# A change to a kernel

A Trainium2 kernel in Tile for eight cores. Each change is traced through the code before it is run; then its result is given, and at the end why.

## The inputs

From the reference program:

~~~python
D_MODEL = 1024
BATCH = 1
SEQ = 512
DEPTH = 2
N_MIXERS = 2
N_A_LAYERS = (DEPTH + 1) // 2
N_B_LAYERS = DEPTH // 2
CONV_KERNEL = 31
POOL_WINDOWS = (2, 4, 8, 16)
N_POOL_GROUPS = len(POOL_WINDOWS)
POOL_GROUP_DIM = D_MODEL // N_POOL_GROUPS
D_FF = ((8 * D_MODEL // 3 + 127) // 128) * 128
FFN_CONV_KERNEL = 3
RMS_EPS = 1e-6
LN_EPS = 1e-5
kernel_name = "hybrid_conformerconv_msnpool_convffn"
_drawn_inputs = setup_float32
def setup_float32(seed: int = 0) -> dict:
    key = jax.random.key(0)
    ks = jax.random.split(key, 24)
    f32 = jnp.float32
    D, G, Cg = D_MODEL, N_POOL_GROUPS, POOL_GROUP_DIM
    nrm = lambda k, shape, sc: jax.random.normal(k, shape, f32) * sc
    gain = lambda k, shape: 1.0 + 0.05 * jax.random.normal(k, shape, f32)
    return {
        "x": jax.random.normal(ks[0], (BATCH, SEQ, D), f32),
        "norm_mix": gain(ks[1], (DEPTH, D)),
        "norm_ffn": gain(ks[2], (DEPTH, D)),
        "conv_w_pw1": nrm(ks[3], (N_A_LAYERS, D, 2 * D), D ** -0.5),
        "conv_b_pw1": nrm(ks[4], (N_A_LAYERS, 2 * D), 0.02),
        "conv_w_dw": nrm(ks[5], (N_A_LAYERS, CONV_KERNEL, D), CONV_KERNEL ** -0.5),
        "conv_b_dw": nrm(ks[6], (N_A_LAYERS, D), 0.02),
        "conv_ln_g": gain(ks[7], (N_A_LAYERS, D)),
        "conv_ln_b": nrm(ks[8], (N_A_LAYERS, D), 0.02),
        "conv_w_pw2": nrm(ks[9], (N_A_LAYERS, D, D), D ** -0.5),
        "conv_b_pw2": nrm(ks[10], (N_A_LAYERS, D), 0.02),
        "pool_w": nrm(ks[11], (N_B_LAYERS, G, Cg, Cg), Cg ** -0.5),
        "pool_b": nrm(ks[12], (N_B_LAYERS, D), 0.02),
        "pool_scale": gain(ks[13], (N_B_LAYERS, D)),
        "ffn_w_up": nrm(ks[14], (DEPTH, D, 2 * D_FF), D ** -0.5),
        "ffn_w_dw": nrm(ks[15], (DEPTH, FFN_CONV_KERNEL, D_FF), FFN_CONV_KERNEL ** -0.5),
        "ffn_b_dw": nrm(ks[16], (DEPTH, D_FF), 0.02),
        "ffn_w_down": nrm(ks[17], (DEPTH, D_FF, D), D_FF ** -0.5),
        "final_norm": gain(ks[18], (D,)),
    }
def setup_float32(seed=0):
    import zlib
    import numpy as np
    out = dict(_drawn_inputs(seed))
    spreads = {}
    factors = {'conv_b_pw1': 4.253,
     'conv_ln_b': 5.035,
     'conv_b_pw2': 3.193,
     'pool_b': 4.289,
     'ffn_b_dw': 4.644}
    for name, (base, spread) in spreads.items():
        noise = np.random.default_rng([zlib.crc32(name.encode()), seed]).standard_normal(out[name].shape)
        drawn = base * np.exp(spread * noise) if base else spread * noise
        out[name] = __import__('jax').numpy.asarray(drawn.astype(out[name].dtype))
    for name, factor in factors.items():
        out[name] = (out[name] * factor).astype(out[name].dtype)
    return out
def setup_inputs():
    return {k: jnp.asarray(v).astype(jnp.bfloat16) for k, v in setup_float32(0).items()}
~~~

## The kernel

This version passes the check below.

~~~python
from concourse import mybir
import concourse.bass as bass
import ml_dtypes
import numpy as np
BF = mybir.dt.bfloat16
F32 = mybir.dt.float32
I32 = mybir.dt.int32
ALU = mybir.AluOpType
ACT = mybir.ActivationFunctionType
NCH = 2
D = 1024
S = 512
P = 128
KT = 8
FFC = 352
MT = [(0, 128), (128, 128), (256, 96)]
TW = S // NCH
TS = TW // 8
HALO = 16
RMS_EPS = 1e-6
LN_EPS = 1e-5
WINS = (2, 4, 8, 16)
ALL = ("core_a", "core_b", "hbm")
def input_shard_spec():
    return {
        "conv_w_dw": (None, None, ALL),
        "conv_b_dw": (None, ALL),
        "ffn_w_dw": (None, None, ALL),
        "ffn_b_dw": (None, ALL),
        "ffn_w_down": (None, ALL, None),
    }
def kernel(tc, ins, outs):
    nc = tc.nc
    out = outs[0]
    x = ins["x"]
    TT, TSC, STT = nc.vector.tensor_tensor, nc.vector.tensor_scalar, nc.vector.scalar_tensor_tensor
    MM = nc.tensor.matmul
    with (
        tc.manual_schedule(),
        tc.sbuf_pool(name="w", bufs=1) as wp,
        tc.sbuf_pool(name="a", bufs=1) as ap_,
        tc.sbuf_pool(name="t", bufs=2) as tp,
        tc.psum_pool(name="pu", bufs=3) as pu,
        tc.psum_pool(name="pd", bufs=2) as pd,
        tc.psum_pool(name="pc", bufs=1) as pc,
    ):
        NX = S // P
        xt = [wp.tile([P, D], BF, name=f"xt{j}") for j in range(NX)]
        for j in range(2):
            nc.sync.dma_start(out=xt[j][:], in_=x[0, j * P:(j + 1) * P, :])
        pa = wp.tile([P, P], BF, name="pa")
        nc.vector.memset(pa[:], 0.0)
        nc.scalar.dma_start(out=pa[0:16, :], in_=ins["norm_mix"].rearrange("l (k p) -> (l k) p", p=P))
        nc.scalar.dma_start(out=pa[16:47, :], in_=ins["conv_w_dw"][0])
        nc.scalar.dma_start(out=pa[47:48, :], in_=ins["conv_b_dw"][0:1, :])
        ident = wp.tile([P, P], BF, name="ident")
        nc.gpsimd.memset(ident[:], 1.0)
        nc.gpsimd.affine_select(out=ident[:], in_=ident[:], compare_op=ALU.is_equal, fill=0.0, base=0,
                                pattern=[[-1, P]], channel_multiplier=1)
        ones = wp.tile([P, P], BF, name="ones")
        nc.vector.memset(ones[:], 1.0 / D)
        half = wp.tile([P, P], F32, name="half")
        nc.vector.memset(half[:], 0.5)
        pb = wp.tile([P, P], BF, name="pb")
        nc.vector.memset(pb[:], 0.0)
        tiny = wp.tile([P, 1], F32, name="tiny")
        nc.vector.memset(tiny[:], 0.0)
        nc.scalar.activation(tiny[:], tiny[:], ACT.Tanh)
        eps = {}
        for e in (RMS_EPS, LN_EPS):
            hi = float(np.float32(e).astype(ml_dtypes.bfloat16))
            t = wp.tile([2, P], BF, name=f"eps{len(eps)}")
            nc.vector.memset(t[:], e - hi)
            nc.vector.memset(t[0:1, :], hi)
            eps[e] = t
        one2 = wp.tile([2, P], BF, name="one2")
        nc.vector.memset(one2[:], 1.0)
        pid = nc.partition_id()
        SYNC = mybir.DependencyInfo(mybir.DependencyClass.Sync, mybir.DependencyReason.DATA)
        w1 = wp.tile([P, KT, 2, P], BF, name="w1")
        for h in (1, 0):
            nc.sync.dma_start(
                out=w1[:, :, h, :],
                in_=ins["conv_w_pw1"][0, :, bass.ds(pid * P + h * D, P)].rearrange("(k p) e -> p k e", p=P))
        for j in range(2, NX):
            nc.sync.dma_start(out=xt[j][:], in_=x[0, j * P:(j + 1) * P, :])
        nc.sync.dma_start(out=pb[0:2, :], in_=ins["conv_b_pw1"][0].rearrange("(h e) -> h e", h=2)[:, bass.ds(pid * P, P)])
        r8 = lambda n: ins[n].rearrange("l (k p) -> (l k) p", p=P)
        for i, n in enumerate(["conv_ln_g", "conv_ln_b"]):
            nc.scalar.dma_start(out=pb[8 + 8 * i:16 + 8 * i, :], in_=r8(n))
        nc.scalar.dma_start(out=pb[24:40, :], in_=r8("norm_ffn"))
        fw = ins["ffn_w_dw"]
        fb = ins["ffn_b_dw"]
        for m, (m0, mw) in enumerate(MT):
            nc.scalar.dma_start(out=pb[64 + 8 * m:70 + 8 * m, 0:mw], in_=fw[:, :, m0:m0 + mw].rearrange("l t f -> (l t) f"))
            nc.scalar.dma_start(out=pb[70 + 8 * m:72 + 8 * m, 0:mw], in_=fb[:, m0:m0 + mw])
        b2r = wp.tile([1, D], BF, name="b2r")
        nc.scalar.dma_start(out=b2r[:], in_=ins["conv_b_pw2"][0:1, :])
        plr = wp.tile([1, D], BF, name="plr")
        nc.scalar.dma_start(out=plr[:], in_=ins["pool_b"][0:1, :])
        w2 = wp.tile([P, KT, D], BF, name="w2")
        wup = [wp.tile([P, KT, 2, FFC], BF, name="wup0"), w2[:, :, 0:2 * FFC].rearrange("p k (h f) -> p k h f", h=2)]
        wdn = [wp.tile([P, 3, D], BF, name=f"wdn{l}") for l in range(2)]
        pw = wp.tile([P, 4, 2, 256], BF, name="pw")
        npw = wp.tile([P, 4, 2, 256], BF, name="npw")
        plsb = wp.tile([P, D], BF, name="plsb")
        gfb = wp.tile([P, 256], BF, name="gfb")
        queue = []
        def big(out_, in_):
            d = nc.sync.dma_start(out=out_, in_=in_)
            if len(queue) >= 2:
                tc.add_manual_dep(d.ins, queue[-2].ins.name, SYNC, reason="two weight loads in flight")
            queue.append(d)
        def load_w2():
            for i in range(4):
                big(w2[:, 2 * i:2 * i + 2, :], ins["conv_w_pw2"][0, 256 * i:256 * (i + 1), :].rearrange("(k p) e -> p k e", p=P))
        def load_up(l):
            for i in range(2):
                for h in range(2):
                    big(wup[l][:, 4 * i:4 * i + 4, h, :],
                        ins["ffn_w_up"][l, 512 * i:512 * (i + 1), bass.ds(pid * FFC + h * 2816, FFC)].rearrange("(k p) f -> p k f", p=P))
        def load_dn(l):
            big(wdn[l][:, 0:2, :], ins["ffn_w_down"][l, 0:256, :].rearrange("(k p) e -> p k e", p=P))
            big(wdn[l][0:96, 2, :], ins["ffn_w_down"][l, 256:352, :])
        def load_pool():
            big(pw[:], ins["pool_w"][0].rearrange("g (k p) e -> p g k e", p=P))
            big(plsb[:], ins["pool_scale"][0:1, :].partition_broadcast(P))
            for q in range(4):
                big(gfb[q * TS:(q + 1) * TS, :], ins["final_norm"][q * 256:(q + 1) * 256].unsqueeze(0).partition_broadcast(TS))
        load_w2()
        load_up(0)
        load_dn(0)
        load_pool()
        AB = [pc.tile([P, 512], F32, name=f"A{c}") for c in range(NCH)]
        def params(src, name):
            ps = pd.tile([P, P], BF, name="dn")
            nc.tensor.transpose(ps[:], src[:], ident[:])
            o = wp.tile([P, P], F32, name=name)
            nc.vector.tensor_copy(o[:], ps[:])
            return o
        prA = params(pa, "prA")
        gmix = [prA[:, 0:8], prA[:, 8:16]]
        wdw = prA[:, 16:47]
        bdw = prA[:, 47:48]
        diag = wp.tile([P, 31, P], BF, name="diag")
        def diags(k0, k1):
            nc.gpsimd.affine_select(out=diag[:, k0:k1, :], in_=wdw[:, k0:k1].unsqueeze(2).to_broadcast([P, k1 - k0, P]),
                                    compare_op=ALU.is_equal, fill=0.0, base=0,
                                    pattern=[[0, k1 - k0], [-1, P]], channel_multiplier=1)
        def bc(col, w):
            return col.unsqueeze(2).to_broadcast([P, KT, w])
        def bk(row, w, k=KT):
            return row.unsqueeze(1).to_broadcast([P, k, w])
        def sums(c, w):
            return AB[c][:, 0:KT * w].rearrange("p (k t) -> p k t", k=KT)
        def meansq(sq, w, e=None):
            ps = pc.tile([P, w], F32, name="ms")[:]
            if e:
                MM(ps, eps[e][:], one2[:, 0:w], start=True, stop=False)
            for k in range(KT):
                MM(ps, ones[:], sq[:, k, :], start=(k == 0 and not e), stop=(k == KT - 1))
            return ps
        def rsqrt(v, w):
            y = tp.tile([P, w], F32, name="ry")
            a = tp.tile([P, w], F32, name="ra")
            b = tp.tile([P, w], F32, name="rb")
            yield TSC(y[:].bitcast(I32), v.bitcast(I32), -0.5, float(0x5F3759DF), ALU.mult, ALU.add)
            yield TT(a[:], y[:], y[:], ALU.mult)
            yield TT(a[:], a[:], v, ALU.mult)
            yield TSC(b[:], a[:], 0.375, -1.25, ALU.mult, ALU.add)
            yield TT(b[:], b[:], a[:], ALU.mult)
            yield STT(y[:], b[:], 1.875, y[:], ALU.add, ALU.mult)
            return y
        def drain(gen):
            while True:
                try:
                    next(gen)
                except StopIteration as e:
                    return e.value
        XT = [ap_.tile([P, KT, TW], BF, name=f"XT{c}") for c in range(NCH)]
        ss = [wp.tile([P, 2], F32, name=f"ss{c}") for c in range(NCH)]
        sqd = wp.tile([P, D], BF, name="sqd")
        def xpose(c):
            for i in range(2):
                j = 2 * c + i
                ps = pd.tile([P, KT, P], BF, name="dn")
                for k in range(KT):
                    nc.tensor.transpose(ps[:, k, :], xt[j][:, k * P:(k + 1) * P], ident[:])
                nc.scalar.activation(sqd[:], xt[j][:], ACT.Square, scale=1.0 / 32, accum_out=ss[c][:, i:i + 1])
                nc.vector.tensor_copy(XT[c][:, :, i * P:(i + 1) * P], ps[:])
                yield 0.9, 0
            TSC(ss[c][:], ss[c][:], RMS_EPS, None, ALU.add)
        def rhalf(c, rs):
            dr = tp.tile([P, 2, P], F32, name="dr")
            ps = pd.tile([P, TW], F32, name="dn")[:]
            for i in range(2):
                TSC(dr[:, i, :], ident[:], rs[:, i:i + 1], None, ALU.mult)
            for i in range(2):
                MM(ps[:, i * P:(i + 1) * P], half[:], dr[:, i, :], start=True, stop=True)
            return ps
        diags(0, 8)
        xpg = xpose(0)
        for _ in xpg:
            pass
        steps = rsqrt(ss[0][:], 2)
        rs0 = None
        for k in range(KT):
            if k < 4:
                nc.gpsimd.tensor_scalar(w1[:, k + 4, 1, :], w1[:, k + 4, 1, :], gmix[0][:, k + 4:k + 5], None, ALU.mult)
                TSC(w1[:, k, 1, :], w1[:, k, 1, :], gmix[0][:, k:k + 1], None, ALU.mult)
            if rs0 is None:
                try:
                    next(steps)
                except StopIteration as e:
                    rs0 = e.value
        rh0 = rhalf(0, rs0)
        for k in range(KT):
            TSC(w1[:, k, 0, :], w1[:, k, 0, :], gmix[0][:, k:k + 1], None, ALU.mult)
        for k0 in (8, 16, 24):
            diags(k0, min(k0 + 8, 31))
        ub = ap_.tile([P, 30 + S], BF, name="ub")
        nc.vector.memset(ub[:, 0:30], 0.0)
        prB = params(pb, "prB")
        lng, lnb = [prB[:, 8 + 8 * i:16 + 8 * i] for i in range(2)]
        gffn = [prB[:, 24:32], prB[:, 32:40]]
        fdw = [[[prB[:, 64 + 8 * m + 3 * l + t:65 + 8 * m + 3 * l + t] for t in range(3)] for m in range(3)] for l in range(2)]
        fdb = [[prB[:, 70 + 8 * m + l:71 + 8 * m + l] for m in range(3)] for l in range(2)]
        b1h = wp.tile([P, 2], F32, name="b1h")
        TSC(b1h[:], prB[:, 0:2], 0.5, None, ALU.mult)
        ict = wp.tile([P, 4, 2, 2 * TS], F32, name="ict")
        for g, w in enumerate(WINS):
            nc.gpsimd.memset(ict[:, g, :, :], 1.0 / w)
            for t in range(w - 1):
                nc.gpsimd.memset(ict[:, g, :, t:t + 1], 1.0 / (t + 1))
        ic0 = ap_.tile([P, 4, 2, TS], F32, name="ic0")
        ics = [ic0[:], ict[:, :, :, TS:]]
        acts = [ap_.tile([P, 3, 2 + S], BF, name=f"act{l}") for l in range(2)]
        for l in range(2):
            nc.gpsimd.memset(acts[l][:, :, 0:2], 0.0)
        SND = [ap_.tile([P, 9, KT, TS], BF, name=f"snd{c}") for c in range(NCH)]
        nc.gpsimd.memset(SND[0][:, 0, :, :], 0.0)
        NPC = 2
        MPP = KT // NPC
        U = [ap_.tile([P, 8, TS], BF, name=f"U_{c}") for c in range(NCH)]
        H1 = [[ap_.tile([P, 8, KT, TS], BF, name=f"H1_{l}_{c}") for c in range(NCH)] for l in range(2)]
        RCV = [[[ap_.tile([P, 8, MPP, TS], BF, name=f"rcv{l}_{c}_{q}") for q in range(NPC)]
                for c in range(NCH)] for l in range(2)]
        RCH = [[ap_.tile([P, 8, MPP, HALO], BF, name=f"rch{c}_{q}") for q in range(NPC)] for c in range(NCH)]
        XH = [ap_.tile([P, 9, KT, HALO], BF, name=f"xh_{c}") for c in range(NCH)]
        Y = [ap_.tile([P, 8, 256], BF, name=f"Y_{c}") for c in range(NCH)]
        allb = [t[:] for t in U + XH + H1[0] + H1[1] + Y] + [t[:] for l in RCV for c in l for t in c] + [t[:] for c in RCH for t in c]
        nsem = NCH * (1 + 1 + 1 + 2 * NPC + 1 + NPC + 1)
        with tc.collective(replica_groups=[list(range(8))], shared_outs=allb, sems=nsem) as cc:
            sems = list(cc.sems)
            def send(dst, src, **kw):
                s = sems.pop()
                inc = cc.remote_dma_broadcast_einops(dst, src, remote_sem=s, **kw)
                cc.wait_inc(s, inc, acquire=[dst])
            def allgather(dst, h):
                send(dst[:].rearrange("p r k t -> p r (k t)"), h[:].rearrange("p k t -> p (k t)"), repeat="R p f -> S p R f")
            done = set()
            def until(flag):
                while flag not in done:
                    yield 0, 0.1
            xown = [ap_.tile([P, KT, TS], BF, name=f"xown{c}") for c in range(NCH)]
            hi = {(1, c): ap_.tile([P, KT, HALO + TS], BF, name=f"x1h{c}") for c in range(NCH)}
            lo = {}
            for c in range(NCH):
                for i in (2, 3):
                    hi[i, c] = ap_.tile([P, KT, TS], BF, name=f"x{i}h{c}")
                for i in (1, 2, 3):
                    lo[i, c] = ap_.tile([P, KT, TS], BF, name=f"x{i}l{c}")
            def split(i, c, src):
                h = hi[i, c][:, :, HALO:] if i == 1 else hi[i, c][:]
                nc.scalar.copy(h, src)
                TT(lo[i, c][:], src, h, ALU.subtract)
            def norm(c, src, w, gain, name):
                sq = tp.tile([P, KT, w], BF, name="sq")
                nc.scalar.activation(sq[:], src, ACT.Square)
                hg = tp.tile([P, KT, w], F32, name="hg")
                TT(hg[:], src, bc(gain, w), ALU.mult)
                yield 0, 0.5
                ps = meansq(sq, w, RMS_EPS)
                yield 0.3, 0.2
                y = drain(rsqrt(ps, w))
                h = tp.tile([P, KT, w], BF, name=name)
                TT(h[:], hg[:], bk(y[:], w), ALU.mult)
                yield 0, 1.7
                return h
            def conv_a(c):
                if c:
                    yield 0, 3.0
                    yield from xpose(c)
                    rs = drain(rsqrt(ss[c][:], 2))
                    rh = rhalf(c, rs)
                    yield 0.5, 0
                else:
                    rh = rh0
                sw = {}
                for h in (1, 0):
                    pp = pu.tile([P, TW], F32, name="up")[:]
                    for k in range(KT):
                        MM(pp, w1[:, k, h, :], XT[c][:, k, :], start=(k == 0), stop=(k == KT - 1))
                    sw[h] = tp.tile([P, TW], F32, name=f"sw{h}")
                    nc.scalar.copy(sw[h][:], pp)
                    TT(sw[h][:], sw[h][:], rh, ALU.mult)
                    if h:
                        th = tp.tile([P, TW], F32, name="th")
                        nc.scalar.activation(th[:], sw[1][:], ACT.Tanh, bias=b1h[:, 1:2])
                        nc.gpsimd.tensor_scalar(th[:], th[:], 1.0, None, ALU.add)
                    yield 1.05, 0
                o = c * TW
                STT(ub[:, 30 + o:30 + o + TW], sw[0][:], b1h[:, 0:1], th[:], ALU.add, ALU.mult)
                nc.gpsimd.tensor_copy(xown[c][:], XT[c][:, :, bass.ds(pid * TS, TS)])
                if c == 0:
                    nc.gpsimd.tensor_copy(ic0[:], ict[:, :, :, bass.ds((pid + 7) // 8 * TS, TS)])
                yield 0, 1.3
                pv = pu.tile([P, TW], F32, name="up")[:]
                for k in range(31):
                    MM(pv, diag[:, k, :], ub[:, o + k:o + k + TW], start=(k == 0), stop=(k == 30))
                    if k % 8 == 7:
                        yield 1.05, 0
                v = tp.tile([P, TW], BF, name="v")
                nc.scalar.activation(v[:], pv, ACT.Identity, bias=bdw)
                done.add(("conv", c))
                yield 0.9, 0.4
                send(U[c][:], v[:].rearrange("p (s t) -> p s t", s=8), rearrange="R p S t -> S p R t")
            def conv_b(c):
                yield 0, 1.3
                u = U[c]
                mean = meansq(u, TS)
                yield 0.25, 0.2
                dl = tp.tile([P, KT, TS], F32, name="dl")
                TT(dl[:], u[:], bk(mean, TS), ALU.subtract)
                po = sums(c, TS)
                MM(po, ident[:], xown[c][:], start=True, stop=False)
                for m in range(KT):
                    MM(po[:, m, :], b2r[0:1, m * P:(m + 1) * P], one2[0:1, 0:TS], start=False, stop=False)
                yield 0.35, 0.2
                sq = tp.tile([P, KT, TS], BF, name="sq")
                nc.scalar.activation(sq[:], dl[:], ACT.Square)
                TT(dl[:], dl[:], bc(lng, TS), ALU.mult)
                yield 0, 0.45
                ps = meansq(sq, TS, LN_EPS)
                yield 0.3, 0.2
                r = drain(rsqrt(ps, TS))
                TT(dl[:], dl[:], bk(r[:], TS), ALU.mult)
                TT(dl[:], dl[:], bc(lnb, TS), ALU.add)
                yield 0, 2.1
                vv = tp.tile([P, KT, TS], BF, name="vv")
                nc.scalar.activation(vv[:], dl[:], ACT.Silu)
                yield 0, 0.4
                for m in range(KT):
                    for k in range(KT):
                        MM(po[:, m, :], w2[:, k, m * P:(m + 1) * P], vv[:, k, :], start=False, stop=(m == KT - 1 and k == KT - 1))
                yield 1.75, 0.1
                h = yield from norm(c, po, TS, gffn[0], "h")
                allgather(H1[0][c], h)
                split(1, c, po)
                yield 0, 0.8
                send(XH[c][:, 1:9, :, :].rearrange("p r k t -> p r (k t)"), hi[1, c][:, :, TS:], repeat="R p k t -> S p R (k t)")
                if c == 0:
                    nc.gpsimd.memset(XH[c][:, 0, :, :], 0.0)
                else:
                    yield from until(("xh", 0))
                    nc.gpsimd.tensor_copy(XH[c][:, 0, :, :], XH[c - 1][:, 8, :, :])
                nc.gpsimd.tensor_copy(hi[1, c][:, :, 0:HALO], XH[c][:, bass.ds(pid, 1), :, :].squeeze(1))
                done.add(("xh", c))
                if c == NCH - 1:
                    load_up(1)
                    load_dn(1)
                    for g in range(4):
                        for k in range(2):
                            nc.gpsimd.tensor_tensor(pw[:, g, k, :], pw[:, g, k, :], plsb[:, g * 256:(g + 1) * 256], ALU.mult)
                    nc.gpsimd.tensor_scalar(npw[:], pw[:], -1.0, None, ALU.mult)
                    nc.gpsimd.tensor_tensor(sbf[:], plr[:], plsb[0:1, :], ALU.mult)
                    nc.gpsimd.tensor_copy(sbh[:], sbf[:])
                    nc.gpsimd.tensor_tensor(sbl[:], sbf[:], sbh[:], ALU.subtract)
                yield 0, 1.4
            sbf = wp.tile([1, D], F32, name="sbf")
            sbh = wp.tile([1, D], BF, name="sbh")
            sbl = wp.tile([1, D], BF, name="sbl")
            def ffn(l, c):
                if c:
                    yield from until(("up", l, c - 1))
                H = H1[l][c]
                act = acts[l]
                hid = tp.tile([P, 3, TW], BF, name="hid")
                o = 2 + c * TW
                for m, (m0, mw) in enumerate(MT):
                    pA = pu.tile([P, TW], F32, name="up")
                    pG = pu.tile([P, TW], F32, name="up")
                    for k in range(KT):
                        MM(pA[0:mw, :], wup[l][:, k, 0, m0:m0 + mw], H[:, :, k, :], start=(k == 0), stop=(k == KT - 1))
                    yield 1.05, 0
                    nc.scalar.activation(act[0:mw, m, o:o + TW], pA[0:mw, :], ACT.Identity)
                    t0 = tp.tile([P, TW], F32, name="t0")
                    nc.scalar.activation(t0[0:mw, :], pA[0:mw, :], ACT.Identity, bias=fdb[l][m][0:mw], scale=fdw[l][m][2][0:mw])
                    STT(t0[0:mw, :], act[0:mw, m, o - 1:o - 1 + TW], fdw[l][m][1][0:mw], t0[0:mw, :], ALU.mult, ALU.add)
                    STT(t0[0:mw, :], act[0:mw, m, o - 2:o - 2 + TW], fdw[l][m][0][0:mw], t0[0:mw, :], ALU.mult, ALU.add)
                    for k in range(KT):
                        MM(pG[0:mw, :], wup[l][:, k, 1, m0:m0 + mw], H[:, :, k, :], start=(k == 0), stop=(k == KT - 1))
                    yield 1.05, 0
                    sg = tp.tile([P, TW], F32, name="sg")
                    nc.scalar.activation(sg[0:mw, :], t0[0:mw, :], ACT.Silu)
                    TT(hid[0:mw, m, :], pG[0:mw, :], sg[0:mw, :], ALU.mult)
                done.add(("up", l, c))
                if l and c == 0:
                    yield from until(("snd", 1))
                snd = SND[c]
                if l == 0 and c:
                    yield from until(("snd", 0))
                    nc.gpsimd.tensor_copy(snd[:, 0, :, HALO:], SND[c - 1][:, 8, :, HALO:])
                pq = {}
                def down(i, ks):
                    if i not in pq:
                        pq[i] = pd.tile([P, 2, TW], F32, name="dn")
                    for j in range(2):
                        for k in ks:
                            mw = MT[k][1]
                            MM(pq[i][:, j, :], wdn[l][0:mw, k, (2 * i + j) * P:(2 * i + j + 1) * P], hid[0:mw, k, :],
                               start=(k == 0 and j == 0), stop=(k == 2 and j == 1))
                down(0, (0, 1))
                down(1, (0, 1))
                yield 1.05, 0.2
                for i in range(4):
                    down(i, (2,) if i < 2 else (0, 1, 2))
                    dst = snd[:, 1:9, 2 * i:2 * i + 2, :]
                    src = pq[i][:].rearrange("p m (s t) -> p s m t", s=8)
                    if i % 2 == 0:
                        nc.scalar.copy(dst, src)
                    else:
                        nc.scalar.copy(dst[:, :, 0, :], src[:, :, 0, :])
                        nc.vector.tensor_copy(dst[:, :, 1, :], src[:, :, 1, :])
                    yield (0.27, 0) if i < 2 else (0.8, 0)
                    if i % 2:
                        q = i // 2
                        ms = slice(q * MPP, (q + 1) * MPP)
                        if i == 3:
                            yield 0, 0.4
                        send(RCV[l][c][q][:], snd[:, 1:9, ms, :], rearrange="R p S m w -> S p R m w")
                        if l == 0:
                            sh = tp.tile([P, 8, MPP, HALO], BF, name="sh")
                            nc.gpsimd.tensor_copy(sh[:], snd[:, 0:8, ms, HALO:])
                            send(RCH[c][q][:], sh[:], rearrange="R p S m w -> S p R m w")
                if l == 0:
                    done.add(("snd", c))
            def reduce(l, c):
                W = TS + (HALO if l == 0 else 0)
                A = sums(c, W)
                i = 1 if l == 0 else 3
                MM(A, ident[:], hi[i, c][:], start=True, stop=False)
                MM(A[:, :, W - TS:], ident[:], lo[i, c][:], start=False, stop=False)
                yield 0.35, 1.2
                for q in range(NPC):
                    ks = slice(q * MPP, (q + 1) * MPP)
                    for r in range(8):
                        MM(A[:, ks, W - TS:], ident[:], RCV[l][c][q][:, r, :, :], start=False, stop=(l == 1 and q == NPC - 1 and r == 7))
                    yield 0.5, 0
                if l == 0:
                    for q in range(NPC):
                        ks = slice(q * MPP, (q + 1) * MPP)
                        for r in range(8):
                            MM(A[:, ks, 0:HALO], ident[:], RCH[c][q][:, r, :, :], start=False, stop=(q == NPC - 1 and r == 7))
                    yield 0.5, 0
                return A
            def pool_mix(c):
                yield from until(("xh", c))
                A = yield from reduce(0, c)
                hp = yield from norm(c, A, TS + HALO, gmix[1], "hp")
                split(2, c, A[:, :, HALO:])
                Sm = pu.tile([P, KT, TS], F32, name="up")[:]
                for g, w in enumerate(WINS):
                    for j in range(w):
                        MM(Sm[:, 2 * g:2 * g + 2, :], ident[:], hp[:, 2 * g:2 * g + 2, HALO - j:HALO - j + TS],
                           start=(g == 0 and j == 0), stop=(g == 3 and j == w - 1))
                pin = tp.tile([P, KT, TS], BF, name="pin")
                TT(pin[:].rearrange("p (g k) t -> p g k t", k=2), Sm.rearrange("p (g k) t -> p g k t", k=2), ics[c], ALU.mult)
                po = sums(c, TS)
                MM(po, ident[:], hi[2, c][:], start=True, stop=False)
                MM(po, ident[:], lo[2, c][:], start=False, stop=False)
                pwv = lambda t, m, k: t[:, m // 2, k, (m % 2) * P:(m % 2 + 1) * P]
                for m in range(KT):
                    MM(po[:, m, :], sbh[0:1, m * P:(m + 1) * P], one2[0:1, 0:TS], start=False, stop=False)
                    MM(po[:, m, :], sbl[0:1, m * P:(m + 1) * P], one2[0:1, 0:TS], start=False, stop=False)
                    for k in range(2):
                        MM(po[:, m, :], pwv(npw, m, k), hp[:, m // 2 * 2 + k, HALO:], start=False, stop=False)
                yield 1.9, 0.1
                for m in range(KT):
                    for k in range(2):
                        MM(po[:, m, :], pwv(pw, m, k), pin[:, m // 2 * 2 + k, :], start=False, stop=(m == KT - 1 and k == 1))
                yield 0.45, 0.1
                h = yield from norm(c, po, TS, gffn[1], "h")
                allgather(H1[1][c], h)
                split(3, c, po)
                yield 0, 2.1
            def final(c):
                A = yield from reduce(1, c)
                sq = tp.tile([P, KT, TS], BF, name="sq")
                nc.scalar.activation(sq[:], A, ACT.Square)
                xf = tp.tile([P, KT, TS], BF, name="xf")
                nc.vector.tensor_copy(xf[:], A)
                yield 0, 0.5
                ps = pc.tile([P, 1], F32, name="ms")[:]
                MM(ps, one2[:], eps[RMS_EPS][:, 0:1], start=True, stop=False)
                for k in range(KT):
                    for q in range(4):
                        MM(ps[q * TS:(q + 1) * TS, :], sq[:, k, :], ones[:, 0:1], start=False, stop=(k == KT - 1))
                pt = pu.tile([P, 2, P], BF, name="up")
                for k in range(KT):
                    q = k // 2
                    nc.tensor.transpose(pt[q * TS:(q + 1) * TS, k % 2, :], xf[:, k, :], ident[:])
                yield 0.6, 0
                r = drain(rsqrt(ps, 1))
                yt = tp.tile([P, 256], BF, name="yt")
                STT(yt[:], pt[:].rearrange("t k p -> t (k p)"), r[:], gfb[:], ALU.mult, ALU.mult)
                yield 0, 1.6
                send(Y[c][:], yt[:], repeat="R t d -> S t R d")
                yield 0, 2.0
                for q in range(4):
                    eng = nc.sync if q % 2 == 0 else nc.scalar
                    eng.dma_start(
                        out=out[0, c * TW:(c + 1) * TW, q * 256:(q + 1) * 256].rearrange("(r t) d -> t r d", r=8),
                        in_=Y[c][q * TS:(q + 1) * TS, :, :])
            def chain(c):
                yield from conv_a(c)
                yield from conv_b(c)
                yield from ffn(0, c)
                yield from pool_mix(c)
                yield from ffn(1, c)
                yield from final(c)
            live = [[0.0, c, chain(c)] for c in range(NCH)]
            t = 0.0
            while live:
                ready = [g for g in live if g[0] <= t + 1e-9]
                if not ready:
                    t = min(g[0] for g in live)
                    continue
                g = min(ready, key=lambda g: g[1])
                try:
                    cost, lat = next(g[2])
                    t += cost
                    g[0] = t + lat
                except StopIteration:
                    live.remove(g)
~~~

## The check

Each version is built for the chip and then run in the instruction-level simulator with its race detector on. The run must end, and the outputs must be finite and agree with the reference within bounds. A version can fail by a data race, a semaphore race, a deadlock, NaN or inf, wrong values, a read of memory that it has not written, or a refusal by the build. The simulator fills memory that was never written with NaN and refuses most reads of bytes that still belong to an earlier tile. Tile gives a tile its slot at its first write; tiles of one tag take their slots in the order in which the code first writes them, while other ready work may be reordered; a deadlock over slots is found when the kernel is built.

## Change 1, to the kernel above

~~~diff
--- before.py
+++ after.py
@@ -68,13 +68,16 @@
         nc.scalar.activation(tiny[:], tiny[:], ACT.Tanh)
         eps = {}
         for e in (RMS_EPS, LN_EPS):
-            hi = float(np.float32(e).astype(ml_dtypes.bfloat16))
-            t = wp.tile([2, P], BF, name=f"eps{len(eps)}")
-            nc.vector.memset(t[:], e - hi)
-            nc.vector.memset(t[0:1, :], hi)
+            b = np.float32(8 * e).astype(ml_dtypes.bfloat16)
+            if float(b) > 8 * e:
+                b = np.nextafter(b, ml_dtypes.bfloat16(0))
+            a = np.nextafter(b, ml_dtypes.bfloat16(1))
+            n = int(round(P * (8 * e - float(b)) / (float(a) - float(b))))
+            t = wp.tile([P, 64], BF, name=f"eps{len(eps)}")
+            nc.gpsimd.memset(t[:], float(b))
+            if n:
+                nc.gpsimd.memset(t[0:n, :], float(a))
             eps[e] = t
-        one2 = wp.tile([2, P], BF, name="one2")
-        nc.vector.memset(one2[:], 1.0)
         pid = nc.partition_id()
         SYNC = mybir.DependencyInfo(mybir.DependencyClass.Sync, mybir.DependencyReason.DATA)
         w1 = wp.tile([P, KT, 2, P], BF, name="w1")
@@ -94,10 +97,8 @@
         for m, (m0, mw) in enumerate(MT):
             nc.scalar.dma_start(out=pb[64 + 8 * m:70 + 8 * m, 0:mw], in_=fw[:, :, m0:m0 + mw].rearrange("l t f -> (l t) f"))
             nc.scalar.dma_start(out=pb[70 + 8 * m:72 + 8 * m, 0:mw], in_=fb[:, m0:m0 + mw])
-        b2r = wp.tile([1, D], BF, name="b2r")
-        nc.scalar.dma_start(out=b2r[:], in_=ins["conv_b_pw2"][0:1, :])
-        plr = wp.tile([1, D], BF, name="plr")
-        nc.scalar.dma_start(out=plr[:], in_=ins["pool_b"][0:1, :])
+        for i, n in enumerate(["conv_b_pw2", "pool_b", "pool_scale"]):
+            nc.scalar.dma_start(out=pb[40 + 8 * i:48 + 8 * i, :], in_=r8(n))
         w2 = wp.tile([P, KT, D], BF, name="w2")
         wup = [wp.tile([P, KT, 2, FFC], BF, name="wup0"), w2[:, :, 0:2 * FFC].rearrange("p k (h f) -> p k h f", h=2)]
         wdn = [wp.tile([P, 3, D], BF, name=f"wdn{l}") for l in range(2)]
@@ -153,10 +154,15 @@
             return row.unsqueeze(1).to_broadcast([P, k, w])
         def sums(c, w):
             return AB[c][:, 0:KT * w].rearrange("p (k t) -> p k t", k=KT)
+        MS = pc.tile([P, 8, 64], F32, name="ms")
+        slots = []
+        def stat(w):
+            slots.append(w)
+            return MS[:, len(slots) % 8, 0:w]
         def meansq(sq, w, e=None):
-            ps = pc.tile([P, w], F32, name="ms")[:]
+            ps = stat(w)
             if e:
-                MM(ps, eps[e][:], one2[:, 0:w], start=True, stop=False)
+                MM(ps, ones[:], eps[e][:, 0:w], start=True, stop=False)
             for k in range(KT):
                 MM(ps, ones[:], sq[:, k, :], start=(k == 0 and not e), stop=(k == KT - 1))
             return ps
@@ -213,7 +219,6 @@
                     next(steps)
                 except StopIteration as e:
                     rs0 = e.value
-        rh0 = rhalf(0, rs0)
         for k in range(KT):
             TSC(w1[:, k, 0, :], w1[:, k, 0, :], gmix[0][:, k:k + 1], None, ALU.mult)
         for k0 in (8, 16, 24):
@@ -225,6 +230,14 @@
         gffn = [prB[:, 24:32], prB[:, 32:40]]
         fdw = [[[prB[:, 64 + 8 * m + 3 * l + t:65 + 8 * m + 3 * l + t] for t in range(3)] for m in range(3)] for l in range(2)]
         fdb = [[prB[:, 70 + 8 * m + l:71 + 8 * m + l] for m in range(3)] for l in range(2)]
+        b2h = wp.tile([P, KT], BF, name="b2h")
+        nc.vector.tensor_copy(b2h[:], prB[:, 40:48])
+        sbf = wp.tile([P, KT], F32, name="sbf")
+        TT(sbf[:], prB[:, 48:56], prB[:, 56:64], ALU.mult)
+        sbh = wp.tile([P, KT], BF, name="sbh")
+        nc.vector.tensor_copy(sbh[:], sbf[:])
+        sbl = wp.tile([P, KT], BF, name="sbl")
+        TT(sbl[:], sbf[:], sbh[:], ALU.subtract)
         b1h = wp.tile([P, 2], F32, name="b1h")
         TSC(b1h[:], prB[:, 0:2], 0.5, None, ALU.mult)
         ict = wp.tile([P, 4, 2, 2 * TS], F32, name="ict")
@@ -289,18 +302,20 @@
                 return h
             def conv_a(c):
                 if c:
-                    yield 0, 3.0
+                    yield 0, 2.0
                     yield from xpose(c)
+                    yield 0, 1.0
                     rs = drain(rsqrt(ss[c][:], 2))
-                    rh = rhalf(c, rs)
-                    yield 0.5, 0
+                    yield 0, 1.0
                 else:
-                    rh = rh0
+                    rs = rs0
                 sw = {}
                 for h in (1, 0):
                     pp = pu.tile([P, TW], F32, name="up")[:]
                     for k in range(KT):
                         MM(pp, w1[:, k, h, :], XT[c][:, k, :], start=(k == 0), stop=(k == KT - 1))
+                    if h:
+                        rh = rhalf(c, rs)
                     sw[h] = tp.tile([P, TW], F32, name=f"sw{h}")
                     nc.scalar.copy(sw[h][:], pp)
                     TT(sw[h][:], sw[h][:], rh, ALU.mult)
@@ -334,8 +349,7 @@
                 TT(dl[:], u[:], bk(mean, TS), ALU.subtract)
                 po = sums(c, TS)
                 MM(po, ident[:], xown[c][:], start=True, stop=False)
-                for m in range(KT):
-                    MM(po[:, m, :], b2r[0:1, m * P:(m + 1) * P], one2[0:1, 0:TS], start=False, stop=False)
+                MM(po, ident[:], bc(b2h[:], TS), start=False, stop=False)
                 yield 0.35, 0.2
                 sq = tp.tile([P, KT, TS], BF, name="sq")
                 nc.scalar.activation(sq[:], dl[:], ACT.Square)
@@ -369,17 +383,13 @@
                 if c == NCH - 1:
                     load_up(1)
                     load_dn(1)
-                    for g in range(4):
-                        for k in range(2):
-                            nc.gpsimd.tensor_tensor(pw[:, g, k, :], pw[:, g, k, :], plsb[:, g * 256:(g + 1) * 256], ALU.mult)
-                    nc.gpsimd.tensor_scalar(npw[:], pw[:], -1.0, None, ALU.mult)
-                    nc.gpsimd.tensor_tensor(sbf[:], plr[:], plsb[0:1, :], ALU.mult)
-                    nc.gpsimd.tensor_copy(sbh[:], sbf[:])
-                    nc.gpsimd.tensor_tensor(sbl[:], sbf[:], sbh[:], ALU.subtract)
                 yield 0, 1.4
-            sbf = wp.tile([1, D], F32, name="sbf")
-            sbh = wp.tile([1, D], BF, name="sbh")
-            sbl = wp.tile([1, D], BF, name="sbl")
+            def fold_pool():
+                yield 0, 27.0
+                for k in range(2):
+                    TT(pw[:, :, k, :], pw[:, :, k, :], plsb[:].rearrange("p (g e) -> p g e", g=4), ALU.mult)
+                    yield 0, 2.0
+                TSC(npw[:], pw[:], -1.0, None, ALU.mult)
             def ffn(l, c):
                 if c:
                     yield from until(("up", l, c - 1))
@@ -387,22 +397,27 @@
                 act = acts[l]
                 hid = tp.tile([P, 3, TW], BF, name="hid")
                 o = 2 + c * TW
+                def up(m, h):
+                    m0, mw = MT[m]
+                    pp = pu.tile([P, TW], F32, name="up")
+                    for k in range(KT):
+                        MM(pp[0:mw, :], wup[l][:, k, h, m0:m0 + mw], H[:, :, k, :], start=(k == 0), stop=(k == KT - 1))
+                    return pp
+                sgs = []
                 for m, (m0, mw) in enumerate(MT):
-                    pA = pu.tile([P, TW], F32, name="up")
-                    pG = pu.tile([P, TW], F32, name="up")
-                    for k in range(KT):
-                        MM(pA[0:mw, :], wup[l][:, k, 0, m0:m0 + mw], H[:, :, k, :], start=(k == 0), stop=(k == KT - 1))
+                    pA = up(m, 0)
                     yield 1.05, 0
                     nc.scalar.activation(act[0:mw, m, o:o + TW], pA[0:mw, :], ACT.Identity)
-                    t0 = tp.tile([P, TW], F32, name="t0")
+                    t0 = tp.tile([P, TW], F32, name=f"t0{m}")
                     nc.scalar.activation(t0[0:mw, :], pA[0:mw, :], ACT.Identity, bias=fdb[l][m][0:mw], scale=fdw[l][m][2][0:mw])
                     STT(t0[0:mw, :], act[0:mw, m, o - 1:o - 1 + TW], fdw[l][m][1][0:mw], t0[0:mw, :], ALU.mult, ALU.add)
                     STT(t0[0:mw, :], act[0:mw, m, o - 2:o - 2 + TW], fdw[l][m][0][0:mw], t0[0:mw, :], ALU.mult, ALU.add)
-                    for k in range(KT):
-                        MM(pG[0:mw, :], wup[l][:, k, 1, m0:m0 + mw], H[:, :, k, :], start=(k == 0), stop=(k == KT - 1))
+                    sgs.append((t0, tp.tile([P, TW], F32, name=f"sg{m}")))
+                for m, (m0, mw) in enumerate(MT):
+                    t0, sg = sgs[m]
+                    nc.scalar.activation(sg[0:mw, :], t0[0:mw, :], ACT.Silu)
+                    pG = up(m, 1)
                     yield 1.05, 0
-                    sg = tp.tile([P, TW], F32, name="sg")
-                    nc.scalar.activation(sg[0:mw, :], t0[0:mw, :], ACT.Silu)
                     TT(hid[0:mw, m, :], pG[0:mw, :], sg[0:mw, :], ALU.mult)
                 done.add(("up", l, c))
                 if l and c == 0:
@@ -414,17 +429,17 @@
                 pq = {}
                 def down(i, ks):
                     if i not in pq:
-                        pq[i] = pd.tile([P, 2, TW], F32, name="dn")
+                        pq[i] = pd.tile([P, 2, TW], F32, name="dn") if i < 2 else pu.tile([P, 2, TW], F32, name="up")
                     for j in range(2):
                         for k in ks:
                             mw = MT[k][1]
                             MM(pq[i][:, j, :], wdn[l][0:mw, k, (2 * i + j) * P:(2 * i + j + 1) * P], hid[0:mw, k, :],
                                start=(k == 0 and j == 0), stop=(k == 2 and j == 1))
-                down(0, (0, 1))
-                down(1, (0, 1))
-                yield 1.05, 0.2
+                for i in range(3):
+                    down(i, (0, 1))
+                    yield 0.55, 0
                 for i in range(4):
-                    down(i, (2,) if i < 2 else (0, 1, 2))
+                    down(i, (2,) if i < 3 else (0, 1, 2))
                     dst = snd[:, 1:9, 2 * i:2 * i + 2, :]
                     src = pq[i][:].rearrange("p m (s t) -> p s m t", s=8)
                     if i % 2 == 0:
@@ -432,7 +447,7 @@
                     else:
                         nc.scalar.copy(dst[:, :, 0, :], src[:, :, 0, :])
                         nc.vector.tensor_copy(dst[:, :, 1, :], src[:, :, 1, :])
-                    yield (0.27, 0) if i < 2 else (0.8, 0)
+                    yield (0.27, 0) if i < 3 else (0.8, 0)
                     if i % 2:
                         q = i // 2
                         ms = slice(q * MPP, (q + 1) * MPP)
@@ -479,10 +494,10 @@
                 po = sums(c, TS)
                 MM(po, ident[:], hi[2, c][:], start=True, stop=False)
                 MM(po, ident[:], lo[2, c][:], start=False, stop=False)
+                MM(po, ident[:], bc(sbh[:], TS), start=False, stop=False)
+                MM(po, ident[:], bc(sbl[:], TS), start=False, stop=False)
                 pwv = lambda t, m, k: t[:, m // 2, k, (m % 2) * P:(m % 2 + 1) * P]
                 for m in range(KT):
-                    MM(po[:, m, :], sbh[0:1, m * P:(m + 1) * P], one2[0:1, 0:TS], start=False, stop=False)
-                    MM(po[:, m, :], sbl[0:1, m * P:(m + 1) * P], one2[0:1, 0:TS], start=False, stop=False)
                     for k in range(2):
                         MM(po[:, m, :], pwv(npw, m, k), hp[:, m // 2 * 2 + k, HALO:], start=False, stop=False)
                 yield 1.9, 0.1
@@ -501,8 +516,8 @@
                 xf = tp.tile([P, KT, TS], BF, name="xf")
                 nc.vector.tensor_copy(xf[:], A)
                 yield 0, 0.5
-                ps = pc.tile([P, 1], F32, name="ms")[:]
-                MM(ps, one2[:], eps[RMS_EPS][:, 0:1], start=True, stop=False)
+                ps = stat(1)
+                MM(ps, ones[:], eps[RMS_EPS][:, 0:1], start=True, stop=False)
                 for k in range(KT):
                     for q in range(4):
                         MM(ps[q * TS:(q + 1) * TS, :], sq[:, k, :], ones[:, 0:1], start=False, stop=(k == KT - 1))
@@ -529,7 +544,7 @@
                 yield from pool_mix(c)
                 yield from ffn(1, c)
                 yield from final(c)
-            live = [[0.0, c, chain(c)] for c in range(NCH)]
+            live = [[0.0, c, chain(c)] for c in range(NCH)] + [[0.0, NCH, fold_pool()]]
             t = 0.0
             while live:
                 ready = [g for g in live if g[0] <= t + 1e-9]
~~~

### Trace

1. Hunks in order:
- `eps`: from `[2, P]` to `[P, 64]` BF, filled on gpsimd; `one2` goes.
- `b2r` and `plr` go; `pb` rows 40 to 63 take three vectors.
- `MS` `[P, 8, 64]` F32 replaces tag "ms"; `stat` rotates eight slots.
- `rhalf` moves into `conv_a`; the waits of chunk 1 change.
- `b2h`, `sbf`, `sbh`, `sbl` come from `prB`; bias matmuls use `bc(...)` as moving operand.
- The pool fold leaves gpsimd for a third generator, `fold_pool`, on vector.
- `ffn`: all A halves come first, then the G halves, with tags `t0{m}` and `sg{m}`; `pq[2]` and `pq[3]` move to tag "up".
- `final` uses `stat(1)` and the new `eps`.

2. Epsilon. `ones` holds 1/1024, so `MM(ps, ones[:], eps[e][:, 0:w], ...)` adds the sum of 128 entries over 1024. The entries must average 8e. For 1e-6, 8e is 1.048576·2^-17, or 134.22 steps of 1/128, so b is 134, a is 135 and n = 28. For 1e-5, 1.31072·128 = 167.77; rounding gives 168, which is above, so `nextafter` brings b to 167 and n = 99. Both memsets start at partition 0. The widest w is `TS + HALO` = 48, below 64. The sums are right.

3. Does anything still use a removed name? The uses of `one2` were in `meansq`, `conv_b`, `pool_mix` and `final`, and each is replaced. `b2r` was read in `conv_b`; `plr` in the removed gpsimd block. `sbf`, `sbh` and `sbl` are now made before `chain` runs. No use is left over.

4. Parameter rows. `r8` gives [8, 128]; i = 0, 1, 2 fill rows 40–47, 48–55 and 56–63, clear of rows 24–39 and 64 up. The `pb` memset and these DMAs come before `params(pb, "prB")`. Then `prB[p, 40+k]` is channel 128k+p, the layout of `po[p, k, t]`. `b2h` is exact, being bf16 data; `sbh + sbl` splits the product `sbf` as before. `bc(b2h[:], TS)` is [P, 8, 32] with last step 0, 256 moving columns, partitions from dim 0. The Trainium skill states no rule on a zero step in a moving operand; it describes an operand as a start with step and count pairs, and a read that repeats an element writes nothing twice.

5. `MS` is 8·64·4 = 2048 bytes, one bank. With pu 3, pd 2 and pc 3 (A0, A1, MS), the total stays at 8. Could a `start=True` in one slot spoil another slot's sum? The Trainium skill's PSUM page says it clears the bank's bits, not the data. Every group in `meansq` and `final` is emitted without a yield inside, and matmuls complete in order, so no group is open when another starts. A finished slot keeps its data. Slot reuse needs eight later `stat` calls, while each result is read in its chain's next step.

6. A vector read of one slot beside a PE write of another is the same bank. `MS` is one tile, and Tile serializes same-bank accesses of two engines within a tensor, so this costs time only.

7. `rhalf` in "dn" (2 slots). Chain 0: `rhalf(0)` at t=0, its last read in the h=0 step at 1.05, before chain 1 touches "dn". Chain 1 holds `rh` across one `yield 1.05, 0`; if chain 0 reached two `down` tiles there, the second would wait for a release emitted later. The loop by hand: chain 0 ends its depthwise conv at 7.45; chain 1 transposes at 7.45 and 8.35, rsqrt at 10.45, `rhalf` at 11.45 and the h=0 read at 12.5. Between those, chain 0 runs only its LN rsqrt and returns 2.1 later. No "dn" tile is wanted. `rs` is held from 10.45 to 11.45, and no other `rsqrt` falls inside that span.

8. Fold order. `npw` and the scaled `pw` have no flag guarding them; does `pool_mix(0)` read them in the code's order before `fold_pool` writes? Chain 0 passes its A matmuls in `conv_b` at 15.9–17.65 and sends H1 at 22.65. It enters `ffn(0,0)` at 24.85: six ups to 31.15, three downs to 32.8, then 33.07, 33.34, 33.61 and 34.41, back at 34.81. All its waits up to 34.41 are zero, so nothing interleaves before then.

9. Fold's first step was due at 29.1, since its `yield 0, 27.0` ran at 2.1. It runs at 34.41 (k=0) and is next due at 36.41. Chain 0 reduces at 34.81, 36.36, 36.91 or later, ending at 38.41; fold's k=1 runs at 38.41, next due at 40.41. Chain 0's norm: 38.91, then 39.51, then 1.7 on to about 41.21. At 40.41 neither chain is ready (chain 1 is due near 41.41), so `TSC(npw[:], ...)` is emitted then. The `npw` matmuls come at 41.21. The margin is thin, 0.8, but it is fixed when the code is built, so Tile sees write before read. Shapes: `pw[:, :, k, :]` and the rearranged `plsb` are both [P, 4, 256].

10. "up" slots with `pq[2]`. Step `down(2, (0, 1))` holds one across later yields. Chain 0 has zero latency from there to its evacuation, so chain 1 never interleaves. When chain 1 holds `pq[2]`, chain 0 can enter with pA, pG, Sm or pt, one at a time, and slots come from a free pool: one held plus at most two. `pq[3]` is written after `pq[2]` is evacuated and is drained without a yield.

11. "dn" with chain 1 holding `pq[0]` and `pq[1]` in `ffn(0,1)`: chain 0's `ffn(1,0)` waits on `until(("snd", 1))` before its downs, set after chain 1's evacuations. `final` uses no "dn".

12. `t0{m}` and `sg{m}`: at most one live per chain per tag, with two buffers. `t0` is read by `Silu` before `up(m, 1)`; the last G product precedes the "up" flag. SBUF: about 8 KiB more for these tags, about 12 KiB less for the removed [1, D] tiles and `sbf`.

13. Weighing. No stale name, slot cycle or open-group clash was found. The riskiest new access is the read of `npw` in `pool_mix(0)`, closed by the emission of `TSC(npw[:], pw[:], -1.0, ...)` at 40.41 against 41.21. The residual doubt is the zero-step moving operand. The forecast is a pass.

Verdict before the run: it passes the check (chance of passing: 86 in 100).

### Result

The version passed the check.

## Why change 1 passed

A near version deadlocked:

~~~text
concourse.bass_interp.DeadlockException: Deadlock detected!
Tile ms_1403 (needed by I-1404, InstMatmult from kernel.py::515) is waiting for a slot of tag 'ms' (without tag= or offset=, a tile's tag is its name) of pool 'pc' (bufs=1); all of that tag's slots are held by ms_1393.
If the tiles on a line above must be live at the same time, raise bufs= for their tag or give some of them another tag.
Core 0, ins I-1405, InstMatmult from kernel.py::518 deadlocked waiting for instruction I-1404, InstMatmult from kernel.py::515 to start in instruction I-1405
[cut]
~~~

From that version to this one:

~~~diff
--- before.py
+++ after.py
@@ -155,6 +155,11 @@
         def sums(c, w):
             return AB[c][:, 0:KT * w].rearrange("p (k t) -> p k t", k=KT)
+        MS = pc.tile([P, 8, 64], F32, name="ms")
+        slots = []
+        def stat(w):
+            slots.append(w)
+            return MS[:, len(slots) % 8, 0:w]
         def meansq(sq, w, e=None):
-            ps = pc.tile([P, w], F32, name="ms")[:]
+            ps = stat(w)
             if e:
                 MM(ps, ones[:], eps[e][:, 0:w], start=True, stop=False)
@@ -512,5 +517,5 @@
                 nc.vector.tensor_copy(xf[:], A)
                 yield 0, 0.5
-                ps = pc.tile([P, 1], F32, name="ms")[:]
+                ps = stat(1)
                 MM(ps, ones[:], eps[RMS_EPS][:, 0:1], start=True, stop=False)
                 for k in range(KT):
~~~

The easiest break was the statistic tag. The near version's message says `ms_1403` waits for the one slot of tag 'ms' held by `ms_1393`; its lines put the waiting matmul I-1404 in `final`, at `MM(ps, ones[:], eps[RMS_EPS][:, 0:1], ...)`.

The holder is chain 1's `meansq` in the `norm` of `pool_mix(1)`: 1 + 8 matmuls fit ids 1394 to 1402, and by the loop that call, at 68.23, is the last step before `final(0)` writes its tile. Such a call yields `0.3, 0.2` before its rsqrt is emitted. Chain 1 is so due at 68.73; `final(0)` is due at 68.73 too and goes first, writes its tile and yields `0.6, 0`, so at 69.33 both chains are ready and the scheduler takes chain 0 again. Its rsqrt then stands ahead of the other chain's on the Vector queue, yet needs I-1404, which needs the slot that the other rsqrt frees. The slot rule comes from the message; the emission order from the code.

Here `MS` is one tile for the whole run and `return MS[:, len(slots) % 8, 0:w]` only hands out views, so no release is awaited. Sharing 2048 bytes of one bank stays right: each group is emitted without a yield, and by the Trainium skill's PSUM page `first_mm` clears the bank's bits, not its data. Each result is read in its chain's next step, long before eight further calls.

On a chip. No chip run of this version is shown, and a pass in the simulator leaves that open.

The trace in hindsight. The forecast was right. Step 5 decided it on the bank side: it shows that the eight-slot `MS` keeps finished sums and that no group is open when another starts. It did not ask what the removed one-slot tag did, so the cycle that `stat` removes was not seen; steps 10 and 11 test slot cycles for "up" and "dn" only.

One false step. Step 9: "Chain 0 reduces at 34.81, 36.36": the second step is due at 36.36 but runs at 36.91, since chain 1's `yield 1.75, 0.1` begins at 35.16; the end at 38.41 stands.

Recounted, `npw` is emitted at 40.41 and read at 41.21, as step 9 says. The pass settles, for the checker, the zero-step moving operand left open in steps 4 and 13.

To carry over. When interleaved chains share a one-slot PSUM tag across a yield, check whether one chain can emit its reader ahead of the other chain's pending reader; if one persistent tile replaces the tag, check that each group closes before the next starts and each result is read before its view is reused.
